# A change to a kernel

A Trainium2 kernel in Tile for eight cores. Each change is traced through the code before it is run; then its result is given, and at the end why.

## The inputs

From the reference program:

~~~python
D_MODEL = 1024
BATCH = 1
SEQ = 512
DEPTH = 2
CHUNK = 64
D_MIX = D_MODEL
N_Q_HEADS = 8
N_KV_HEADS = 2
HEAD_DIM = 64
D_ATTN = N_Q_HEADS * HEAD_DIM
D_KV = N_KV_HEADS * HEAD_DIM
WINDOW = 128
WINDOW_CHUNKS = WINDOW // CHUNK
D_CONV = D_MIX // 4
CONV_WIDTH = 31
D_SC = D_MIX // 4
SC_WIDTH = 3
N_IN = D_ATTN + 2 * D_KV + 2 * D_CONV + 3 * D_SC
D_FF = 2816
RMS_EPS = 1e-6
LN_EPS = 1e-5
NEG_INF = -1e30
kernel_name = "hybrid_conformer_shortconv_swa_sink_encoder"
_drawn_inputs = setup_float32
def setup_float32(seed: int = 0) -> dict:
    key = jax.random.key(0)
    ks = jax.random.split(key, 16)
    nrm = jax.random.normal
    f32 = jnp.float32
    x = nrm(ks[0], (BATCH, SEQ, D_MODEL), f32)
    g_norm = 1.0 + 0.02 * nrm(ks[1], (DEPTH, 3, D_MODEL), f32)
    w_ff_gate = nrm(ks[2], (DEPTH, 2, D_MODEL, D_FF), f32) * D_MODEL ** -0.5
    w_ff_up = nrm(ks[3], (DEPTH, 2, D_MODEL, D_FF), f32) * D_MODEL ** -0.5
    w_ff_down = nrm(ks[4], (DEPTH, 2, D_FF, D_MODEL), f32) * D_FF ** -0.5
    w_in = nrm(ks[5], (DEPTH, D_MODEL, N_IN), f32) * D_MODEL ** -0.5
    w_dw31 = nrm(ks[6], (DEPTH, CONV_WIDTH, D_CONV), f32) * CONV_WIDTH ** -0.5
    b_dw31 = 0.02 * nrm(ks[7], (DEPTH, D_CONV), f32)
    g_ln_conv = 1.0 + 0.02 * nrm(ks[8], (DEPTH, D_CONV), f32)
    b_ln_conv = 0.02 * nrm(ks[9], (DEPTH, D_CONV), f32)
    w_sc3 = nrm(ks[10], (DEPTH, SC_WIDTH, D_SC), f32) * SC_WIDTH ** -0.5
    sinks = 0.5 * nrm(ks[11], (DEPTH, N_Q_HEADS), f32)
    g_grp = 1.0 + 0.02 * nrm(ks[12], (DEPTH, D_MIX), f32)
    w_out = nrm(ks[13], (DEPTH, D_MIX, D_MODEL), f32) * D_MIX ** -0.5
    g_final = 1.0 + 0.02 * nrm(ks[14], (D_MODEL,), f32)
    return {"x": x, "g_norm": g_norm, "w_ff_gate": w_ff_gate, "w_ff_up": w_ff_up,
            "w_ff_down": w_ff_down, "w_in": w_in, "w_dw31": w_dw31, "b_dw31": b_dw31,
            "g_ln_conv": g_ln_conv, "b_ln_conv": b_ln_conv, "w_sc3": w_sc3, "sinks": sinks,
            "g_grp": g_grp, "w_out": w_out, "g_final": g_final}
def setup_float32(seed=0):
    import zlib
    import numpy as np
    out = dict(_drawn_inputs(seed))
    spreads = {}
    factors = {'g_ln_conv': 4.74, 'b_ln_conv': 4.794, 'sinks': 8.0, 'g_grp': 2.827, 'g_final': 2.886}
    for name, (base, spread) in spreads.items():
        noise = np.random.default_rng([zlib.crc32(name.encode()), seed]).standard_normal(out[name].shape)
        drawn = base * np.exp(spread * noise) if base else spread * noise
        out[name] = __import__('jax').numpy.asarray(drawn.astype(out[name].dtype))
    for name, factor in factors.items():
        out[name] = (out[name] * factor).astype(out[name].dtype)
    return out
def setup_inputs():
    return {k: jnp.asarray(v).astype(jnp.bfloat16) for k, v in setup_float32(0).items()}
~~~

## The kernel

This version passes the check below. Lines that stand in the diff are not repeated here, as marked.

~~~python
# ... lines 1 to 4 stand in the diff
AL = mybir.AluOpType
AF = mybir.ActivationFunctionType
BF = mybir.dt.bfloat16
# ... lines 8 to 13 stand in the diff
def input_shard_spec():
    return {
        "w_ff_gate": (None, None, None, SH),
# ... lines 17 to 40 stand in the diff
        for n in (1024, 512, 256):
            ones[n] = cst.tile([128, 128], BF, name=f"ones{n}")
            pool.memset(ones[n][:], 1.0 / n)
        one1 = cst.tile([128, 128], BF, name="one1")
        pool.memset(one1[:], 1.0)
        maskt = cst.tile([128, 128], BF, name="maskt")
# ... lines 47 to 116 stand in the diff
            y = tmp.tile([P, n], F32, name="rs_y" + tag)
            a = tmp.tile([P, n], F32, name="rs_a" + tag)
            z = tmp.tile([P, n], F32, name="rs_z" + tag)
            dve.tensor_scalar(s[:], src, float(eps), None, op0=AL.add)
            dve.tensor_scalar(y[:].bitcast(U32), s[:].bitcast(U32), 1, 0x7FFFFFFF,
                              op0=AL.logical_shift_right, op1=AL.bitwise_xor)
            dve.scalar_tensor_tensor(a[:], y[:], RS_C * RS_C, y[:], op0=AL.mult, op1=AL.mult)
            dve.tensor_tensor(a[:], a[:], s[:], op=AL.mult)
            dve.scalar_tensor_tensor(z[:], a[:], 3.0, y[:], op0=AL.subtract, op1=AL.mult)
            dve.scalar_tensor_tensor(a[:], z[:], RS_C * RS_C * 0.25, z[:], op0=AL.mult, op1=AL.mult)
# ... lines 127 to 166 stand in the diff
                    for j in range(2):
                        pe.transpose(pt[:, k, 128 * j:128 * j + 128], xn[j][:, 128 * (4 * q + k):128 * (4 * q + k) + 128], ident[:])
                for k in range(4):
                    kk = 4 * q + k
                    o = hf[h][:, :, kk, :]
                    i = pt[:, k, :].rearrange("p (b t) -> p b t", t=32)
                    if k % 2:
# ... lines 174 to 234 stand in the diff
            hw = act_p.tile([128, 8, 128], BF, name="hw")
            hc = act_p.tile([128, 8, 64], BF, name="hc")
# ... lines 237 to 271 stand in the diff
                dve.tensor_reduce(mx[:, g:g + 1], pS[g][:], axis=AX.X, op=AL.max)
            ngm = tmp.tile([128, 2], F32, name="m_ngm")
            dve.scalar_tensor_tensor(ngm[:], mx[:], -0.125, nsk[:, l, :], op0=AL.mult, op1=AL.min)
            E = tmp.tile([128, 2, 128], BF, name="m_E")
            sme = tmp.tile([128, 2], F32, name="m_sum")
            eme = tmp.tile([128, 2], F32, name="m_es")
            for g in range(2):
                act.activation(E[:, g, :], pS[g][:], AF.Exp, bias=ngm[:, g:g + 1], scale=0.125, accum_out=sme[:, g:g + 1])
                act.activation(eme[:, g:g + 1], sk[:, l, g:g + 1], AF.Exp, bias=ngm[:, g:g + 1])
            den = tmp.tile([128, 2], F32, name="m_den")
            dve.tensor_tensor(den[:], sme[:], eme[:], op=AL.add)
            dve.reciprocal(den[:], den[:])
# ... lines 284 to 335 stand in the diff
            t2 = tmp.tile([128, 2, 32], F32, name="m_t2")
            act.activation(t2[:], zn[:], AF.Tanh)
            dve.scalar_tensor_tensor(y[:, 4:6, :], t2[:], 1.0, zn[:], op0=AL.add, op1=AL.mult)
            yq = tmp.tile([128, 8, 32], BF, name="m_yq")
# ... lines 340 to 389 stand in the diff
~~~

## The check

Each version is built for the chip and then run in the instruction-level simulator with its race detector on. The run must end, and the outputs must be finite and agree with the reference within bounds. A version can fail by a data race, a semaphore race, a deadlock, NaN or inf, wrong values, a read of memory that it has not written, or a refusal by the build. The simulator fills memory that was never written with NaN and refuses most reads of bytes that still belong to an earlier tile. Tile gives a tile its slot at its first write; tiles of one tag take their slots in the order in which the code first writes them, while other ready work may be reordered; a deadlock over slots is found when the kernel is built.

## Change 1, to the kernel above

~~~diff
--- before.py
+++ after.py
@@ -1,4 +1,5 @@
 import numpy as np
+from contextlib import ExitStack
 from concourse import mybir, bass
 from concourse.masks import make_identity
 G = [list(range(8))]
@@ -8,6 +9,7 @@
 F32 = mybir.dt.float32
 U32 = mybir.dt.uint32
 AX = mybir.AxisListType
+ET = mybir.EngineType
 SH = ("core_a", "core_b", "hbm")
 FJ = [128, 128, 96]
 RS_C = 1.8348540878271592e-20
@@ -17,24 +19,103 @@
         "w_ff_up": (None, None, None, SH),
         "w_ff_down": (None, None, SH, None),
     }
+class Plan:
+    def __init__(self):
+        self.pe = 0.0
+        self.dma = 0.0
+        self.pool = 4.0
+        self.have = {}
+        self.marks = {}
+        self.loads = []
+        self.pool_q = []
+    def mark(self, k):
+        self.marks[k] = self.marks.get(k, 0) + 1
+    def pump(self):
+        while self.loads and self.dma <= self.pe + 1.0 and self.loads[0][0]():
+            _, cost, key, emit = self.loads.pop(0)
+            emit()
+            self.dma = max(self.dma, self.pe) + cost
+            if key:
+                self.have[key] = self.dma + 2.0
+        while self.pool_q and self.pool <= self.pe and self.pool_q[0][0]():
+            _, cost, emit = self.pool_q.pop(0)
+            emit()
+            self.pool = max(self.pool, self.pe) + cost
+    def exchange(self, start):
+        self.dma = max(self.dma, start) + 1.46
+        return self.dma + 0.5
+    def run(self, streams):
+        ready = [0.0] * len(streams)
+        live = set(range(len(streams)))
+        while live:
+            self.pump()
+            now = [s for s in sorted(live) if ready[s] <= self.pe]
+            if now:
+                s = now[0]
+            else:
+                s = min(live, key=lambda i: (ready[i], i))
+                self.pe = ready[s]
+                self.pump()
+            try:
+                cost, until = next(streams[s])
+            except StopIteration:
+                live.discard(s)
+                continue
+            self.pe += cost
+            ready[s] = max(until, self.pe)
 def kernel(tc, ins, outs):
     nc = tc.nc
     out = outs[0]
     pid = nc.partition_id()
     pe, dve, act, pool = nc.tensor, nc.vector, nc.scalar, nc.gpsimd
+    plan = Plan()
+    last = {}
     table = np.zeros((8, 128), np.float32)
     table[0:2, 0:64] = -1e30
     mask_tab = nc.inline_tensor(table, name="masktab")
-    from contextlib import ExitStack
     with ExitStack() as es:
         cst = es.enter_context(tc.sbuf_pool(name="cst", bufs=1))
-        ffw = es.enter_context(tc.sbuf_pool(name="ffw", bufs=2))
-        mxw = es.enter_context(tc.sbuf_pool(name="mxw", bufs=1))
         act_p = es.enter_context(tc.sbuf_pool(name="actp", bufs=2))
         tmp = es.enter_context(tc.sbuf_pool(name="tmp", bufs=2))
-        pg = es.enter_context(tc.psum_pool(name="pg", bufs=2))
-        pd = es.enter_context(tc.psum_pool(name="pd", bufs=2))
+        pf = es.enter_context(tc.psum_pool(name="pf", bufs=4))
         sm = es.enter_context(tc.psum_pool(name="sm", bufs=4))
+        wgs, wus, wds = ([cst.tile(sh, BF, name=f"{n}{i}") for i in range(2)]
+                         for n, sh in (("wg", [128, 8, 352]), ("wu", [128, 8, 352]), ("wd", [128, 3, 1024])))
+        stg = cst.tile([128, 4096], BF, name="stg")
+        xs = [stg[:, 1024 * i:1024 * i + 1024] for i in range(4)]
+        wqs = stg[:].rearrange("p (k c) -> p k c", c=512)
+        wq = cst.tile([128, 8, 512], BF, name="wq")
+        wr = cst.tile([128, 8, 1536], BF, name="wr")
+        wo = cst.tile([128, 8, 1024], BF, name="wo")
+        D = cst.tile([128, 68, 128], BF, name="D")
+        hb = [cst.tile([128, 10, 8, 32], BF, name=f"hb{h}") for h in range(2)]
+        hf = [cst.tile([128, 8, 8, 32], BF, name=f"hf{h}") for h in range(2)]
+        rv = [cst.tile([128, 8, 256], BF, name=f"rv{h}") for h in range(2)]
+        frt = cst.tile([64, 8, 1024], BF, name="frt")
+        fr = [frt[0:32], frt[32:64]]
+        xr = [cst.tile([128, 8, 32], F32, name=f"xr{h}") for h in range(2)]
+        for i in range(4):
+            nc.sync.dma_start(out=xs[i], in_=ins["x"][0, 128 * i:128 * i + 128, :])
+        xo = tmp.tile([64, 1024], BF, name="xo", bufs=1)
+        va = cst.tile([96, 128], BF, name="va")
+        vb = cst.tile([124, 128], BF, name="vb")
+        dq = nc.scalar.dma_start
+        dq(out=va[0:48, :], in_=ins["g_norm"].rearrange("l i (k p) -> (l i k) p", p=128))
+        for h in range(2):
+            dq(out=xo[32 * h:32 * h + 32, :], in_=ins["x"][0, bass.ds(256 * h + 32 * pid, 32), :])
+        dq(out=vb[:], in_=ins["w_dw31"].rearrange("l t (k p) -> (l t k) p", p=128))
+        dq(out=va[48:56, :], in_=ins["g_final"].rearrange("(k p) -> k p", p=128))
+        for l in range(2):
+            dq(out=va[56 + 8 * l:60 + 8 * l, :].rearrange("t (g d) -> t g d", g=2),
+               in_=ins["g_grp"][l, 0:512].rearrange("(g t d) -> t g d", g=2, d=64))
+            dq(out=va[60 + 8 * l:64 + 8 * l, :], in_=ins["g_grp"][l, 512:1024].rearrange("(k p) -> k p", p=128))
+        dq(out=va[72:76, :], in_=ins["b_dw31"].rearrange("l (k p) -> (l k) p", p=128))
+        dq(out=va[76:80, :], in_=ins["g_ln_conv"].rearrange("l (k p) -> (l k) p", p=128))
+        dq(out=va[80:84, :], in_=ins["b_ln_conv"].rearrange("l (k p) -> (l k) p", p=128))
+        dq(out=va[84:96, :], in_=ins["w_sc3"].rearrange("l t (k p) -> (l t k) p", p=128))
+        skb = cst.tile([128, 2, 2], BF, name="skb")
+        for t in range(4):
+            dq(out=skb[32 * t:32 * t + 32], in_=ins["sinks"].rearrange("l (g t) -> t l g", t=4)[t:t + 1].broadcast_to([32, 2, 2]))
         ident = cst.tile([128, 128], BF, name="ident")
         make_identity(nc, ident[:])
         ones = {}
@@ -47,70 +128,16 @@
         pool.memset(maskt[:], 0.0)
         for p0 in (0, 64):
             pool.dma_start(out=maskt[p0:p0 + 1, :], in_=mask_tab[bass.ds(pid, 1), :])
-        xst = mxw.tile([128, 4, 1024], BF, name="stg")
-        xs = [xst[:, i] for i in range(4)]
-        for i in range(4):
-            nc.sync.dma_start(out=xs[i], in_=ins["x"][0, 128 * i:128 * i + 128, :])
-        xo = tmp.tile([64, 1024], BF, name="xo", bufs=1)
-        def load_ff(l, i):
-            wg = ffw.tile([128, 8, 352], BF, name="wg")
-            wu = ffw.tile([128, 8, 352], BF, name="wu")
-            wd = ffw.tile([128, 3, 1024], BF, name="wd")
-            nc.sync.dma_start(out=wg[:], in_=ins["w_ff_gate"][l, i].rearrange("(k p) c -> p k c", p=128))
-            nc.sync.dma_start(out=wu[:], in_=ins["w_ff_up"][l, i].rearrange("(k p) c -> p k c", p=128))
-            nc.sync.dma_start(out=wd[:, 0:2], in_=ins["w_ff_down"][l, i, 0:256].rearrange("(k p) c -> p k c", p=128))
-            nc.sync.dma_start(out=wd[0:96, 2], in_=ins["w_ff_down"][l, i, 256:352])
-            return wg, wu, wd
-        def load_mix(l):
-            wqs = mxw.tile([128, 8, 512], BF, name="stg")
-            wq = mxw.tile([128, 8, 512], BF, name="wq")
-            wr = mxw.tile([128, 8, 1536], BF, name="wr")
-            wo = mxw.tile([128, 8, 1024], BF, name="wo")
-            nc.sync.dma_start(out=wqs[:], in_=ins["w_in"][l, :, 0:512].rearrange("(k p) c -> p k c", p=128))
-            for c in range(3):
-                nc.sync.dma_start(out=wr[:, :, 512 * c:512 * c + 512],
-                                  in_=ins["w_in"][l, :, 512 + 512 * c:1024 + 512 * c].rearrange("(k p) c -> p k c", p=128))
-            for g in range(2):
-                nc.sync.dma_start(out=wo[64 * g:64 * g + 64, 0:4, :],
-                                  in_=ins["w_out"][l, 256 * g:256 * g + 256, :].rearrange("(t d) c -> d t c", d=64))
-            nc.sync.dma_start(out=wo[:, 4:8, :], in_=ins["w_out"][l, 512:1024, :].rearrange("(k p) c -> p k c", p=128))
-            for k in range(8):
-                dve.tensor_copy(wq[:, k, :].rearrange("p (t g d) -> p g t d", g=2, d=64),
-                                wqs[:, k, :].rearrange("p (g t d) -> p g t d", g=2, d=64))
-            return wq, wr, wo
-        W = load_ff(0, 0)
-        va = cst.tile([96, 128], BF, name="va")
-        vb = cst.tile([124, 128], BF, name="vb")
-        dq = nc.scalar.dma_start
-        dq(out=va[0:48, :], in_=ins["g_norm"].rearrange("l i (k p) -> (l i k) p", p=128))
-        for h in range(2):
-            dq(out=xo[32 * h:32 * h + 32, :], in_=ins["x"][0, bass.ds(256 * h + 32 * pid, 32), :])
-        dq(out=va[48:56, :], in_=ins["g_final"].rearrange("(k p) -> k p", p=128))
-        for l in range(2):
-            dq(out=va[56 + 8 * l:60 + 8 * l, :].rearrange("t (g d) -> t g d", g=2),
-               in_=ins["g_grp"][l, 0:512].rearrange("(g t d) -> t g d", g=2, d=64))
-            dq(out=va[60 + 8 * l:64 + 8 * l, :], in_=ins["g_grp"][l, 512:1024].rearrange("(k p) -> k p", p=128))
-        dq(out=va[72:76, :], in_=ins["b_dw31"].rearrange("l (k p) -> (l k) p", p=128))
-        dq(out=va[76:80, :], in_=ins["g_ln_conv"].rearrange("l (k p) -> (l k) p", p=128))
-        dq(out=va[80:84, :], in_=ins["b_ln_conv"].rearrange("l (k p) -> (l k) p", p=128))
-        dq(out=va[84:96, :], in_=ins["w_sc3"].rearrange("l t (k p) -> (l t k) p", p=128))
-        dq(out=vb[:], in_=ins["w_dw31"].rearrange("l t (k p) -> (l t k) p", p=128))
-        skb = cst.tile([128, 2, 2], BF, name="skb")
-        for t in range(4):
-            dq(out=skb[32 * t:32 * t + 32], in_=ins["sinks"].rearrange("l (g t) -> t l g", t=4)[t:t + 1].broadcast_to([32, 2, 2]))
+        pool.memset(hb[0][:, 0:2], 0.0)
         cv = cst.tile([128, 224], F32, name="cv")
-        pst = sm.tile([128, 2, 128], BF, name="ps")
-        pe.transpose(pst[:, 0, 0:96], va[:], ident[0:96, 0:96])
-        pe.transpose(pst[:, 1, 0:124], vb[:], ident[0:124, 0:124])
-        dve.tensor_copy(cv[:, 0:96], pst[:, 0, 0:96])
-        dve.tensor_scalar(cv[:, 96:220], pst[:, 1, 0:124], 0.5, None, op0=AL.mult)
-        dve.tensor_scalar(cv[:, 76:84], cv[:, 76:84], 0.5, None, op0=AL.mult)
         nsk = cst.tile([128, 2, 2], F32, name="nsk")
-        dve.tensor_scalar(nsk[:], skb[:], -1.0, None, op0=AL.mult)
         sk = cst.tile([128, 2, 2], F32, name="sk")
-        dve.tensor_copy(sk[:], skb[:])
+        def mm(*a, **k):
+            last["pe"] = pe.matmul(*a, **k)
         def gcol(r, n=8):
             return cv[:, r:r + n]
+        def bc(ap, n):
+            return ap.unsqueeze(2).broadcast_to([ap.shape[0], ap.shape[1], n])
         def rsqrt4(src, eps, n, tag):
             P = src.shape[0]
             s = tmp.tile([P, n], F32, name="rs_s" + tag)
@@ -127,40 +154,111 @@
             dve.tensor_tensor(a[:], a[:], s[:], op=AL.mult)
             dve.scalar_tensor_tensor(y[:], a[:], 3.0, z[:], op0=AL.subtract, op1=AL.mult)
             return y, 0.25 * RS_C
-        def bc(ap, n):
-            return ap.unsqueeze(2).broadcast_to([ap.shape[0], ap.shape[1], n])
-        def norm_send(xr, grow, dst):
-            sq = tmp.tile([128, 8, 32], BF, name="n_sq")
-            act.activation(sq[:], xr[:], AF.Square)
-            xg = tmp.tile([128, 8, 32], F32, name="n_xg")
-            dve.tensor_tensor(xg[:], xr[:], bc(gcol(grow), 32), op=AL.mult)
-            ps = sm.tile([128, 32], F32, name="ps")
+        def mid(ap, n):
+            return ap.unsqueeze(1).broadcast_to([ap.shape[0], n, ap.shape[1]])
+        SYNC = mybir.DependencyInfo(mybir.DependencyClass.Sync, mybir.DependencyReason.DATA)
+        def load(dst, src):
+            def emit():
+                i = nc.sync.dma_start(out=dst, in_=src)
+                if "pe" in last:
+                    tc.add_manual_dep(i.ins, last["pe"].ins.name, SYNC, reason="pace")
+            return emit
+        def add_load(gate, cost, key, dst, src):
+            plan.loads.append((gate, cost, key, load(dst, src)))
+        def yes():
+            return True
+        def count(k, n=2):
+            return lambda: plan.marks.get(k, 0) >= n
+        def add_ff(l, i, gate):
+            s = (2 * l + i) % 2
+            for k in (0, 4):
+                for w, n in ((wgs, "w_ff_gate"), (wus, "w_ff_up")):
+                    add_load(gate, 1.15, f"gu{l}{i}", w[s][:, k:k + 4],
+                             ins[n][l, i, 128 * k:128 * k + 512].rearrange("(k p) c -> p k c", p=128))
+            for j in range(3):
+                add_load(gate, 0.75, f"dn{l}{i}", wds[s][0:FJ[j], j], ins["w_ff_down"][l, i, 128 * j:128 * j + FJ[j]])
+        def add_win(l, gate):
+            for k in (0, 4):
+                add_load(gate, 1.6, f"q{l}", wqs[:, k:k + 4],
+                         ins["w_in"][l, 128 * k:128 * k + 512, 0:512].rearrange("(k p) c -> p k c", p=128))
+            for c in range(6):
+                add_load(gate, 1.6, f"r{l}", wr[:, :, 256 * c:256 * c + 256],
+                         ins["w_in"][l, :, 512 + 256 * c:768 + 256 * c].rearrange("(k p) c -> p k c", p=128))
+        def add_wout(l, gate):
+            for g in range(2):
+                add_load(gate, 1.6, f"o{l}", wo[64 * g:64 * g + 64, 0:4, :],
+                         ins["w_out"][l, 256 * g:256 * g + 256, :].rearrange("(t d) c -> d t c", d=64))
+            for k in (4, 6):
+                add_load(gate, 1.6, f"o{l}", wo[:, k:k + 2, :],
+                         ins["w_out"][l, 128 * k:128 * k + 256, :].rearrange("(k p) c -> p k c", p=128))
+        def arrived(key):
+            return lambda: key in plan.have and plan.have[key] + 0.5 <= plan.pe
+        def both(a, b):
+            return lambda: a() and b()
+        def add_perm(l, gate):
+            def one(k):
+                def emit():
+                    pool.tensor_copy(wq[:, k, :].rearrange("p (t g d) -> p g t d", g=2, d=64),
+                                     wqs[:, k, :].rearrange("p (g t d) -> p g t d", g=2, d=64))
+                    if k == 7:
+                        plan.have[f"p{l}"] = plan.pool + 1.0
+                return emit
             for k in range(8):
-                pe.matmul(ps[:], ones[1024][:], sq[:, k, :], start=(k == 0), stop=(k == 7))
-            r, f = rsqrt4(ps[:], 1e-6, 32, "n")
-            dve.scalar_tensor_tensor(dst, xg[:], f, r[:].unsqueeze(1).broadcast_to([128, 8, 32]),
-                                     op0=AL.mult, op1=AL.mult)
-        hb = [cst.tile([128, 10, 8, 32], BF, name=f"hb{h}") for h in range(2)]
-        hf = [cst.tile([128, 8, 8, 32], BF, name=f"hf{h}") for h in range(2)]
-        rv = [cst.tile([128, 8, 256], BF, name=f"rv{h}") for h in range(2)]
-        frt = cst.tile([64, 8, 1024], BF, name="frt")
-        fr = [frt[0:32], frt[32:64]]
-        pool.memset(hb[0][:, 0:2], 0.0)
-        xr = [cst.tile([128, 8, 32], F32, name=f"xr{h}") for h in range(2)]
-        pso = sm.tile([128, 8, 64], BF, name="ps")
-        for k in range(8):
-            pe.transpose(pso[:, k, :], xo[:, 128 * k:128 * k + 128], ident[0:64, 0:64])
-        for h in range(2):
-            dve.tensor_copy(xr[h][:], pso[:, :, 32 * h:32 * h + 32])
-        for h in range(2):
+                plan.pool_q.append((gate, 1.07, one(k)))
+        def add_diag(l, gate):
+            def one(i):
+                w = cv[:, 96 + 62 * l + i:97 + 62 * l + i] if i < 62 else cv[:, 22 + 6 * l + i:23 + 6 * l + i]
+                def emit():
+                    pool.tensor_scalar(D[:, i, :], ident[:], w, None, op0=AL.mult)
+                    if i == 67:
+                        plan.have[f"D{l}"] = plan.pool + 0.5
+                return emit
+            for i in range(68):
+                plan.pool_q.append((gate, 0.3, one(i)))
+        add_ff(0, 0, yes)
+        add_win(0, count("pro"))
+        add_wout(0, count("pro"))
+        add_ff(0, 1, count("pro"))
+        add_ff(1, 0, count("ff00"))
+        add_win(1, count("proj0"))
+        add_wout(1, count("mix0"))
+        add_ff(1, 1, count("ff01"))
+        add_diag(0, count("vec", 1))
+        add_perm(0, arrived("q0"))
+        add_diag(1, count("mix0"))
+        add_perm(1, arrived("q1"))
+        def need(*keys):
+            while any(k not in plan.have for k in keys):
+                yield 0.0, plan.pe + 0.5
+            yield 0.0, max(plan.have[k] for k in keys)
+        def vectors():
+            pst = sm.tile([128, 2, 128], BF, name="ps")
+            pe.transpose(pst[:, 0, 0:96], va[:], ident[0:96, 0:96])
+            pe.transpose(pst[:, 1, 0:124], vb[:], ident[0:124, 0:124])
+            dve.tensor_copy(cv[:, 0:96], pst[:, 0, 0:96])
+            dve.tensor_scalar(cv[:, 96:220], pst[:, 1, 0:124], 0.5, None, op0=AL.mult)
+            dve.tensor_scalar(cv[:, 76:84], cv[:, 76:84], 0.5, None, op0=AL.mult)
+            dve.tensor_scalar(nsk[:], skb[:], -1.0, None, op0=AL.mult)
+            dve.tensor_copy(sk[:], skb[:])
+            plan.mark("vec")
+        def own_x():
+            pso = sm.tile([128, 8, 64], BF, name="ps")
+            for k in range(8):
+                pe.transpose(pso[:, k, :], xo[:, 128 * k:128 * k + 128], ident[0:64, 0:64])
+            for h in range(2):
+                dve.tensor_copy(xr[h][:], pso[:, :, 32 * h:32 * h + 32])
+        def prologue(h):
             ss = tmp.tile([128, 2], F32, name="p_ss")
             xn = [xs[2 * h], xs[2 * h + 1]]
             junk = tmp.tile([128, 1024], BF, name="p_junk", bufs=1)
             for j in range(2):
-                act.activation(junk[:], xs[2 * h + j], AF.Square, scale=1.0 / 32, accum_out=ss[:, j:j + 1])
+                act.activation(junk[:], xn[j], AF.Square, scale=1.0 / 32, accum_out=ss[:, j:j + 1])
             r, f = rsqrt4(ss[:], 1e-6, 2, "p")
             for j in range(2):
-                dve.tensor_scalar(xn[j], xs[2 * h + j], r[:, j:j + 1], f, op0=AL.mult, op1=AL.mult)
+                dve.tensor_scalar(xn[j], xn[j], r[:, j:j + 1], f, op0=AL.mult, op1=AL.mult)
+            yield 0.0, 6.0 + h
+            if h == 0:
+                vectors()
             for q in range(2):
                 pt = sm.tile([128, 4, 256], BF, name="ps")
                 for k in range(4):
@@ -174,61 +272,75 @@
                         dve.tensor_scalar(o, i, cv[:, kk:kk + 1], None, op0=AL.mult)
                     else:
                         act.activation(o, i, AF.Copy, scale=cv[:, kk:kk + 1])
-        def ff(h, hT, W, cc, sem):
-            wg, wu, wd = W
+            if h == 1:
+                own_x()
+            plan.mark("pro")
+            yield 1.2, plan.pe + 1.2 + 1.0
+        def ff(l, i, h, cc, sem):
+            s = (2 * l + i) % 2
+            wg, wu, wd = wgs[s], wus[s], wds[s]
+            hT = hf[h]
+            yield from need(f"gu{l}{i}")
             aT = act_p.tile([128, 3, 256], BF, name="aT")
             for j in range(3):
                 M = FJ[j]
-                ps = pg.tile([128, 2, 256], F32, name="pgu")
+                ps = pf.tile([128, 2, 256], F32, name="pf")
                 for e, w in enumerate((wg, wu)):
                     for k in range(8):
-                        pe.matmul(ps[0:M, e, :].rearrange("p (b t) -> p b t", t=32), w[:, k, 128 * j:128 * j + M],
-                                  hT[:, :, k, :], start=(k == 0), stop=(k == 7))
+                        mm(ps[0:M, e, :].rearrange("p (b t) -> p b t", t=32), w[:, k, 128 * j:128 * j + M],
+                           hT[:, :, k, :], start=(k == 0), stop=(k == 7))
+                    if e == 0:
+                        yield 1.05, 0
                 th = tmp.tile([128, 256], F32, name="f_th")
                 t1 = tmp.tile([128, 256], F32, name="f_t1")
                 act.activation(th[0:M], ps[0:M, 0, :], AF.Tanh, scale=0.5)
                 dve.scalar_tensor_tensor(t1[0:M], th[0:M], 1.0, ps[0:M, 1, :], op0=AL.add, op1=AL.mult)
                 dve.tensor_tensor(aT[0:M, j, :], t1[0:M], ps[0:M, 0, :], op=AL.mult)
+                yield 1.05, (plan.pe + 1.05 + 1.5 if j == 2 else 0)
+            yield from need(f"dn{l}{i}")
             snd = act_p.tile([128, 8, 256], BF, name="snd")
             sv = snd[:].rearrange("p s (d t) -> p d s t", t=32)
             for d2 in range(4):
-                ps = pd.tile([128, 2, 256], F32, name="pdn")
+                ps = pf.tile([128, 2, 256], F32, name="pf")
                 for e in range(2):
                     dt = 2 * d2 + e
                     for j in range(3):
-                        pe.matmul(ps[:, e, :], wd[0:FJ[j], j, 128 * dt:128 * dt + 128], aT[0:FJ[j], j, :],
-                                  start=(j == 0), stop=(j == 2))
+                        mm(ps[:, e, :], wd[0:FJ[j], j, 128 * dt:128 * dt + 128], aT[0:FJ[j], j, :],
+                           start=(j == 0), stop=(j == 2))
                 for e in range(2):
                     act.activation(sv[:, 2 * d2 + e], ps[:, e, :].rearrange("p (s t) -> p s t", t=32), AF.Copy)
+                if d2 < 3:
+                    yield 0.8, 0
+            plan.mark(f"ff{l}{i}")
             n = cc.remote_dma_broadcast_einops(rv[h][:], snd[:], remote_sem=sem, rearrange="R P S F -> S P R F")
             cc.wait_inc(sem, n, acquire=[rv[h][:]])
-        def reduce_x(h):
+            yield 0.8, plan.exchange(plan.pe + 0.8 + 1.2)
             ps = sm.tile([128, 256], F32, name="ps")
             for r in range(8):
-                pe.matmul(ps[:], ident[:], rv[h][:, r, :], start=(r == 0), stop=(r == 7))
+                mm(ps[:], ident[:], rv[h][:, r, :], start=(r == 0), stop=(r == 7))
             dve.scalar_tensor_tensor(xr[h][:], ps[:].rearrange("p (d t) -> p d t", t=32), 0.25, xr[h][:],
                                      op0=AL.mult, op1=AL.add)
-        def gather(cc, sem, dst, dtile, src):
+            yield 1.0, 0
+        def norm(h, grow, dst):
+            sq = tmp.tile([128, 8, 32], BF, name="n_sq")
+            act.activation(sq[:], xr[h][:], AF.Square)
+            xg = tmp.tile([128, 8, 32], F32, name="n_xg")
+            dve.tensor_tensor(xg[:], xr[h][:], bc(gcol(grow), 32), op=AL.mult)
+            yield 0.0, plan.pe + 1.0
+            ps = sm.tile([128, 32], F32, name="ps")
+            for k in range(8):
+                mm(ps[:], ones[1024][:], sq[:, k, :], start=(k == 0), stop=(k == 7))
+            r, f = rsqrt4(ps[:], 1e-6, 32, "n")
+            dve.scalar_tensor_tensor(dst, xg[:], f, mid(r[:], 8), op0=AL.mult, op1=AL.mult)
+        def gather(cc, sem, dst, src):
             n = cc.remote_dma_broadcast_einops(dst, src, remote_sem=sem, repeat="R p f -> S p R f")
-            cc.wait_inc(sem, n, acquire=[dtile])
-        def norm_gather(h, grow, cc, sem, dst, dtile):
+            cc.wait_inc(sem, n, acquire=[dst])
+        def norm_gather(h, grow, cc, sem, dst):
             hs = act_p.tile([128, 256], BF, name="hs")
-            norm_send(xr[h], grow, hs[:].rearrange("p (d t) -> p d t", t=32))
-            gather(cc, sem, dst, dtile, hs[:])
-        def build_diag(l):
-            D = mxw.tile([128, 68, 128], BF, name="D")
-            for i in range(68):
-                if i < 62:
-                    w = cv[:, 96 + 62 * l + i:97 + 62 * l + i]
-                else:
-                    w = cv[:, 84 + 6 * l + i - 62:85 + 6 * l + i - 62]
-                if i % 3:
-                    act.activation(D[:, i, :], ident[:], AF.Copy, scale=w)
-                else:
-                    dve.tensor_scalar(D[:, i, :], ident[:], w, None, op0=AL.mult)
-            return D
-        def mix(l, h, MW, D):
-            wq, wr, wo = MW
+            yield from norm(h, grow, hs[:].rearrange("p (d t) -> p d t", t=32))
+            gather(cc, sem, dst, hs[:])
+            yield 0.25, plan.exchange(plan.pe + 0.25 + 2.8)
+        def mix(l, h):
             b = hb[h]
             if h == 1:
                 dve.tensor_copy(b[:, 0:2], hb[0][:, 8:10])
@@ -237,35 +349,36 @@
             key0 = nc.s_assert_within(pid & 6, 0, 6)
             dve.tensor_copy(hw[:].rearrange("p k (b t) -> p b k t", t=32), b[:, bass.ds(key0, 4)])
             act.activation(hc[:].rearrange("p k (b t) -> p b k t", t=32), b[:, bass.ds(1 + pid, 2)], AF.Copy)
+            yield 0.0, plan.pe + 0.9
+            yield from need(f"p{l}", f"r{l}")
             p1 = sm.tile([128, 256], F32, name="ps")
             for t in range(4):
                 for k in range(8):
-                    pe.matmul(p1[:, 32 * t:32 * t + 32], wq[:, k, 128 * t:128 * t + 128], hc[:, k, 32:64],
-                              start=(k == 0), stop=(k == 7))
+                    mm(p1[:, 32 * t:32 * t + 32], wq[:, k, 128 * t:128 * t + 128], hc[:, k, 32:64],
+                       start=(k == 0), stop=(k == 7))
             for k in range(8):
-                pe.matmul(p1[:, 128:256], wr[:, k, 0:128], hw[:, k, :], start=(k == 0), stop=(k == 7))
+                mm(p1[:, 128:256], wr[:, k, 0:128], hw[:, k, :], start=(k == 0), stop=(k == 7))
             qk = tmp.tile([128, 256], BF, name="m_qk")
             act.activation(qk[:], p1[:], AF.Copy)
-            p2 = sm.tile([128, 192], F32, name="ps")
-            for k in range(8):
-                pe.matmul(p2[:, 0:128], hw[:, k, :], wr[:, k, 128:256], start=(k == 0), stop=(k == 7))
-            for c in range(2):
+            yield 1.4, 0
+            pa = sm.tile([128, 4, 64], F32, name="ps")
+            for i, c0 in enumerate([256, 384, 512, 640]):
                 for k in range(8):
-                    pe.matmul(p2[:, 128 + 32 * c:160 + 32 * c], wr[:, k, 768 + 128 * c:896 + 128 * c], hc[:, k, 32:64],
-                              start=(k == 0), stop=(k == 7))
-            vs = tmp.tile([128, 128], BF, name="m_v")
-            dve.tensor_copy(vs[:], p2[:, 0:128])
-            sbs = tmp.tile([128, 2, 32], F32, name="m_sb")
-            dve.tensor_copy(sbs[:], p2[:, 128:192].rearrange("p (c t) -> p c t", t=32))
+                    mm(pa[:, i, :], wr[:, k, c0:c0 + 128], hc[:, k, :], start=(k == 0), stop=(k == 7))
+            th = tmp.tile([128, 2, 64], F32, name="m_th")
+            act.activation(th[:], pa[:, 2:4, :], AF.Tanh, scale=0.5)
+            zp = tmp.tile([128, 4, 64], BF, name="m_zp")
+            dve.scalar_tensor_tensor(zp[:, 0:2, :], th[:], 1.0, pa[:, 0:2, :], op0=AL.add, op1=AL.mult)
+            yield 1.1, 0
             pS = []
             for g in range(2):
                 p = sm.tile([128, 128], F32, name="ps")
                 lo = 64 * g
                 if h == 0:
-                    pe.matmul(p[:], one1[lo:lo + 64, :], maskt[lo:lo + 64, :], start=True, stop=False)
+                    mm(p[:], one1[lo:lo + 64, :], maskt[lo:lo + 64, :], start=True, stop=False)
                 for t in range(4):
-                    pe.matmul(p[32 * t:32 * t + 32, :], qk[lo:lo + 64, 32 * t:32 * t + 32], qk[lo:lo + 64, 128:256],
-                              start=(h == 1), stop=True, tile_position=(lo, 32 * t))
+                    mm(p[32 * t:32 * t + 32, :], qk[lo:lo + 64, 32 * t:32 * t + 32], qk[lo:lo + 64, 128:256],
+                       start=(h == 1), stop=True, tile_position=(lo, 32 * t))
                 pS.append(p)
             mx = tmp.tile([128, 2], F32, name="m_mx")
             for g in range(2):
@@ -284,52 +397,72 @@
             Pn = tmp.tile([128, 2, 128], BF, name="m_P")
             for g in range(2):
                 dve.tensor_scalar(Pn[:, g, :], E[:, g, :], den[:, g:g + 1], None, op0=AL.mult)
+            tP = plan.pe + 0.5 + 2.6
+            yield 0.5, 0
+            pc = sm.tile([128, 320], F32, name="ps")
+            pcv = pc[:, 0:256].rearrange("p (i t) -> p i t", t=64)
+            for i, c0 in enumerate([1024, 1152, 1280, 1408]):
+                for k in range(8):
+                    mm(pcv[:, i, :], wr[:, k, c0:c0 + 128], hc[:, k, :], start=(k == 0), stop=(k == 7))
+            for c in range(2):
+                for k in range(8):
+                    mm(pc[:, 256 + 32 * c:288 + 32 * c], wr[:, k, 768 + 128 * c:896 + 128 * c], hc[:, k, 32:64],
+                       start=(k == 0), stop=(k == 7))
+            scs = tmp.tile([128, 2, 64], F32, name="m_sc")
+            act.activation(scs[:], pcv[:, 0:2, :], AF.Copy)
+            dve.tensor_tensor(zp[:, 2:4, :], scs[:], pcv[:, 2:4, :], op=AL.mult)
+            sbs = tmp.tile([128, 2, 32], F32, name="m_sb")
+            act.activation(sbs[:], pc[:, 256:320].rearrange("p (c t) -> p c t", t=32), AF.Copy)
+            yield 1.5, 0
+            p2 = sm.tile([128, 128], F32, name="ps")
+            for k in range(8):
+                mm(p2[:], hw[:, k, :], wr[:, k, 128:256], start=(k == 0), stop=(k == 7))
+            vs = tmp.tile([128, 128], BF, name="m_v")
+            act.activation(vs[:], p2[:], AF.Copy)
+            plan.mark(f"proj{l}")
+            yield 0.55, 0
+            yield from need(f"D{l}")
+            pz = sm.tile([128, 4, 32], F32, name="ps")
+            y = tmp.tile([128, 8, 32], F32, name="m_y")
+            for c in range(2):
+                for t in range(31):
+                    mm(pz[:, c, :], D[:, 2 * t + c, :], zp[:, c, 2 + t:34 + t], start=(t == 0), stop=(t == 30))
+            for c in range(2):
+                for t in range(3):
+                    mm(pz[:, 2 + c, :], D[:, 62 + 2 * t + c, :], zp[:, 2 + c, 30 + t:62 + t], start=(t == 0), stop=(t == 2))
+            zb = tmp.tile([128, 2, 32], BF, name="m_zb")
+            dve.tensor_tensor(zb[:], pz[:, 0:2, :], bc(gcol(72 + 2 * l, 2), 32), op=AL.add)
+            dve.tensor_tensor(y[:, 6:8, :], pz[:, 2:4, :], sbs[:], op=AL.mult)
+            tz = plan.pe + 1.9 + 0.4
+            yield 1.9, tP
             pT = sm.tile([128, 2, 128], BF, name="ps")
             for g in range(2):
                 pe.transpose(pT[:, g, :], Pn[:, g, :], ident[:])
             PT = tmp.tile([128, 2, 128], BF, name="m_PT")
-            dve.tensor_copy(PT[:], pT[:])
-            pO = sm.tile([128, 128], F32, name="ps")
-            for g in range(2):
-                pe.matmul(pO[64 * g:64 * g + 64, :], vs[:, 64 * g:64 * g + 64], PT[:, g, :], start=True, stop=True,
-                          tile_position=(0, 64 * g))
-            y = tmp.tile([128, 8, 32], F32, name="m_y")
-            act.activation(y[:, 0:4, :], pO[:].rearrange("p (t q) -> p t q", q=32), AF.Copy)
-            pc = sm.tile([128, 8, 64], F32, name="ps")
-            cols = [256, 384, 512, 640, 1024, 1152, 1280, 1408]
-            for i, c0 in enumerate(cols):
-                for k in range(8):
-                    pe.matmul(pc[:, i, :], wr[:, k, c0:c0 + 128], hc[:, k, :], start=(k == 0), stop=(k == 7))
-            th = tmp.tile([128, 2, 64], F32, name="m_th")
-            act.activation(th[:], pc[:, 2:4, :], AF.Tanh, scale=0.5)
-            zp = tmp.tile([128, 4, 64], BF, name="m_zp")
-            dve.scalar_tensor_tensor(zp[:, 0:2, :], th[:], 1.0, pc[:, 0:2, :], op0=AL.add, op1=AL.mult)
-            scs = tmp.tile([128, 2, 64], F32, name="m_sc")
-            act.activation(scs[:], pc[:, 4:6, :], AF.Copy)
-            dve.tensor_tensor(zp[:, 2:4, :], scs[:], pc[:, 6:8, :], op=AL.mult)
-            pz = sm.tile([128, 4, 32], F32, name="ps")
-            for c in range(2):
-                for t in range(31):
-                    pe.matmul(pz[:, c, :], D[:, 2 * t + c, :], zp[:, c, 2 + t:34 + t], start=(t == 0), stop=(t == 30))
-            for c in range(2):
-                for t in range(3):
-                    pe.matmul(pz[:, 2 + c, :], D[:, 62 + 2 * t + c, :], zp[:, 2 + c, 30 + t:62 + t], start=(t == 0), stop=(t == 2))
-            dve.tensor_tensor(y[:, 6:8, :], pz[:, 2:4, :], sbs[:], op=AL.mult)
-            zb = tmp.tile([128, 2, 32], BF, name="m_zb")
-            dve.tensor_tensor(zb[:], pz[:, 0:2, :], bc(gcol(72 + 2 * l, 2), 32), op=AL.add)
+            act.activation(PT[:], pT[:], AF.Copy)
+            tO = plan.pe + 0.15 + 0.6
+            yield 0.15, tz
             pm = sm.tile([128, 32], F32, name="ps")
             for c in range(2):
-                pe.matmul(pm[:], ones[256][:], zb[:, c, :], start=(c == 0), stop=(c == 1))
+                mm(pm[:], ones[256][:], zb[:, c, :], start=(c == 0), stop=(c == 1))
             zc = tmp.tile([128, 2, 32], F32, name="m_zc")
-            dve.tensor_tensor(zc[:], zb[:], pm[:].unsqueeze(1).broadcast_to([128, 2, 32]), op=AL.subtract)
+            dve.tensor_tensor(zc[:], zb[:], mid(pm[:], 2), op=AL.subtract)
             zq = tmp.tile([128, 2, 32], BF, name="m_zq")
             act.activation(zq[:], zc[:], AF.Square)
+            tq = plan.pe + 0.06 + 0.8
+            yield 0.06, tO
+            pO = sm.tile([128, 128], F32, name="ps")
+            for g in range(2):
+                mm(pO[64 * g:64 * g + 64, :], vs[:, 64 * g:64 * g + 64], PT[:, g, :], start=True, stop=True,
+                   tile_position=(0, 64 * g))
+            act.activation(y[:, 0:4, :], pO[:].rearrange("p (t q) -> p t q", q=32), AF.Copy)
+            yield 0.15, tq
             pv = sm.tile([128, 32], F32, name="ps")
             for c in range(2):
-                pe.matmul(pv[:], ones[256][:], zq[:, c, :], start=(c == 0), stop=(c == 1))
+                mm(pv[:], ones[256][:], zq[:, c, :], start=(c == 0), stop=(c == 1))
             r, f = rsqrt4(pv[:], 1e-5, 32, "n")
             zn = tmp.tile([128, 2, 32], F32, name="m_zn")
-            dve.scalar_tensor_tensor(zn[:], zc[:], f, r[:].unsqueeze(1).broadcast_to([128, 2, 32]), op0=AL.mult, op1=AL.mult)
+            dve.scalar_tensor_tensor(zn[:], zc[:], f, mid(r[:], 2), op0=AL.mult, op1=AL.mult)
             for c in range(2):
                 dve.tensor_scalar(zn[:, c, :], zn[:, c, :], cv[:, 76 + 2 * l + c:77 + 2 * l + c],
                                   cv[:, 80 + 2 * l + c:81 + 2 * l + c], op0=AL.mult, op1=AL.add)
@@ -340,50 +473,61 @@
             act.activation(yq[:], y[:], AF.Square)
             yg = tmp.tile([128, 8, 32], F32, name="m_yg")
             dve.tensor_tensor(yg[:], y[:], bc(gcol(56 + 8 * l), 32), op=AL.mult)
+            yield 0.06, plan.pe + 3.8
             pr = sm.tile([128, 3, 32], F32, name="ps")
             grp = [(0, 4, 512), (4, 2, 256), (6, 2, 256)]
             for gi, (s0, n, cnt) in enumerate(grp):
                 for i in range(n):
-                    pe.matmul(pr[:, gi, :], ones[cnt][:], yq[:, s0 + i, :], start=(i == 0), stop=(i == n - 1))
+                    mm(pr[:, gi, :], ones[cnt][:], yq[:, s0 + i, :], start=(i == 0), stop=(i == n - 1))
             r, f = rsqrt4(pr[:].rearrange("p g t -> p (g t)"), 1e-6, 96, "g")
             yb = tmp.tile([128, 8, 32], BF, name="m_yb")
             for gi, (s0, n, cnt) in enumerate(grp):
                 dve.scalar_tensor_tensor(yb[:, s0:s0 + n, :], yg[:, s0:s0 + n, :], f,
-                                         r[:, 32 * gi:32 * gi + 32].unsqueeze(1).broadcast_to([128, n, 32]),
-                                         op0=AL.mult, op1=AL.mult)
+                                         mid(r[:, 32 * gi:32 * gi + 32], n), op0=AL.mult, op1=AL.mult)
+            yield 0.25, plan.pe + 2.9
+            yield from need(f"o{l}")
             pw = sm.tile([128, 8, 32], F32, name="ps")
             for dt in range(8):
                 for k in range(8):
-                    pe.matmul(pw[:, dt, :], wo[:, k, 128 * dt:128 * dt + 128], yb[:, k, :], start=(k == 0), stop=(k == 7))
+                    mm(pw[:, dt, :], wo[:, k, 128 * dt:128 * dt + 128], yb[:, k, :], start=(k == 0), stop=(k == 7))
             dve.tensor_tensor(xr[h][:], xr[h][:], pw[:], op=AL.add)
+            plan.mark(f"mix{l}")
+            yield 1.75, 0
+        def final(h, cc, sem):
+            hs = act_p.tile([128, 256], BF, name="hs")
+            yield from norm(h, 48, hs[:].rearrange("p (d t) -> p d t", t=32))
+            yield 0.25, plan.pe + 0.25 + 2.3
+            pt = sm.tile([32, 1024], BF, name="ps")
+            for k in range(8):
+                pe.transpose(pt[:, 128 * k:128 * k + 128], hs[:, 32 * k:32 * k + 32], ident[:])
+            fst = act_p.tile([64, 1024], BF, name="fs")
+            fs = fst[32 * h:32 * h + 32]
+            dve.tensor_copy(fs[:, 0:512], pt[:, 0:512])
+            act.activation(fs[:, 512:1024], pt[:, 512:1024], AF.Copy)
+            gather(cc, sem, fr[h], fs)
+            nc.sync.dma_start(out=out[0, 256 * h:256 * h + 256, :].rearrange("(r t) c -> t r c", t=32), in_=fr[h])
+            yield 0.6, 0
         with tc.collective(replica_groups=G, shared_outs=[t[:] for t in (*hb, *hf, *rv)] + fr, sems=24) as cc:
-            sems = iter(cc.sems)
-            for l in range(2):
-                MW = load_mix(l)
-                D = build_diag(l)
-                for h in range(2):
-                    ff(h, hf[h], W, cc, next(sems))
-                    reduce_x(h)
-                    norm_gather(h, 24 * l + 8, cc, next(sems), hb[h][:, 2:10].rearrange("p b k t -> p b (k t)"), hb[h][:, 2:10])
-                W = load_ff(l, 1)
-                for h in range(2):
-                    mix(l, h, MW, D)
-                    norm_gather(h, 24 * l + 16, cc, next(sems), hf[h][:].rearrange("p b k t -> p b (k t)"), hf[h][:])
-                W2 = load_ff(1, 0) if l == 0 else None
-                for h in range(2):
-                    ff(h, hf[h], W, cc, next(sems))
-                    reduce_x(h)
+            sems = list(cc.sems)
+            def stream(h):
+                it = iter(sems[12 * h:12 * h + 12])
+                hfv = hf[h][:].rearrange("p b k t -> p b (k t)")
+                hbv = hb[h][:, 2:10].rearrange("p b k t -> p b (k t)")
+                yield from prologue(h)
+                for l in range(2):
+                    yield from ff(l, 0, h, cc, next(it))
+                    yield from norm_gather(h, 24 * l + 8, cc, next(it), hbv)
+                    plan.mark(f"h{l}{h}")
+                    if h == 1:
+                        while f"h{l}0" not in plan.marks:
+                            yield 0.0, plan.pe + 0.5
+                    yield from mix(l, h)
+                    yield from norm_gather(h, 24 * l + 16, cc, next(it), hfv)
+                    yield from ff(l, 1, h, cc, next(it))
                     if l == 0:
-                        norm_gather(h, 24, cc, next(sems), hf[h][:].rearrange("p b k t -> p b (k t)"), hf[h][:])
+                        yield from norm_gather(h, 24, cc, next(it), hfv)
                     else:
-                        hs = act_p.tile([128, 256], BF, name="hs")
-                        norm_send(xr[h], 48, hs[:].rearrange("p (d t) -> p d t", t=32))
-                        pf = sm.tile([32, 1024], BF, name="ps")
-                        for k in range(8):
-                            pe.transpose(pf[:, 128 * k:128 * k + 128], hs[:, 32 * k:32 * k + 32], ident[:])
-                        fst = act_p.tile([64, 1024], BF, name="fs")
-                        fs = fst[32 * h:32 * h + 32]
-                        dve.tensor_copy(fs, pf[:])
-                        gather(cc, next(sems), fr[h], frt[32 * h:32 * h + 32], fs)
-                        nc.sync.dma_start(out=out[0, 256 * h:256 * h + 256, :].rearrange("(r t) c -> t r c", t=32), in_=fr[h])
-                W = W2
+                        yield from final(h, cc, next(it))
+            with tc.manual_schedule(engines={ET.PE, ET.Activation, ET.DVE, ET.Pool, ET.SP}):
+                plan.run([stream(0), stream(1)])
+            assert not plan.loads and not plan.pool_q, (len(plan.loads), len(plan.pool_q))
~~~

### Trace

1. The hunks in order.
- Imports and `Plan`: a build-time clock (`pe`, `dma`, `pool`) that decides when loads, Pool work and stream segments are emitted.
- Pools: `ffw` and `mxw` become fixed `cst` tiles (`wgs`, `wus`, `wds`, `stg`, `wq`, `wr`, `wo`, `D`). PSUM `pg` 2 + `pd` 2 become `pf` 4.
- Constant loads move up; `xs` and `wqs` are views of `stg`.
- Helpers: `mm` records the last matmul, and `load` adds a dependency on it. The permutation and the diagonals move to Pool.
- `prologue`, `ff`, `norm`, `mix` and `final` become generators; `mix` is reordered.
- Driver: two streams interleave under `tc.manual_schedule`, with 12 semaphores set aside for each.

2. Space. The moved weights take the same bytes as before: gate, up and down 2 × (5632 + 5632 + 6144) = 34816 per partition, plus stg, wq, wr, wo and D at their old single copies. No growth. PSUM is `pf` 4 + `sm` 4 = 8 banks; [128,2,256] F32 is 2048 bytes, one bank, and `pc` is 320 × 4 = 1280 bytes. It fits.

3. Do fixed weight buffers lose data? Tile orders by emission, so an overwrite must be emitted after the last old read.
- Set 0 is reused by ff(1,0): gate `count("ff00")`, two marks, each placed after the `wd` matmuls.
- Set 1 is reused by ff(1,1): gate `ff01`, the same.
- `stg`: `add_win(0, count("pro"))` follows both prologues' transposes. The second load waits for two `proj0` marks, and each stream got past `need("p0")` first, so all eight copies out of `wqs` are already emitted.
- `wr`: gate `proj0`; the `p2` matmuls are its last reader and precede the mark.
- `wo` and `D`: gate `mix0`, after `pw`.
- `wq`: perm 1 waits for `q1`, itself after `proj0`.
All hold.

4. A sharper question: `plan.have[key]` is set by the first of several loads with one key, and `need` reads it once. Can a consumer be emitted before the remaining loads? That would read unwritten weights. The clock for gu00 (four loads at 1.15):
- pe 0: load 1, dma 1.15. Both prologues run their first part, ready at 6 and 7.
- pe 6: load 2, dma 7.15. Stream 0 runs `vectors` and its transposes; pe 7.2.
- pe 7.2: load 3, dma 8.35, and the first diagonal. Stream 1 runs; pe 8.4, `pro` = 2.
- pe 8.4: load 4, dma 9.55, have 11.55. Only now does stream 0 reach `need("gu00")`, so it waits until 11.55.
All four loads precede the first matmul.

5. Same question for dn00: loads 1 and 2 go out at pe 9.4 and load 3 at 11.55, before the gate matmuls even start. Safe. Then q0 goes at 11.55 and 13.65, and r0 at 14.7, 16.8, 17.85, 19.95, 21.55. Stream 0's exchange pushes dma to about 25.8, and the sixth r0 goes at about 25.25. Stream 0 is ready again only at 26.3 and still has `norm_gather` before `mix`. Safe.

6. Later keys. `pump` emits about one Pool item per call, since `pool = max(pool, pe) + cost`. Perm 0 sits behind 68 diagonals, so `p0` comes at roughly pe 55 to 60, with the streams polling 0.5 at a time. Each poll also pumps loads: o0 (6.4), ff01 (6.85) and ff10 (6.85) after about 27 are all out by about 51 even with exchanges. Hence o0, gu01 and gu10 are complete before use. `arrived("q0")` cannot fire half-loaded, because perm 0 is queued behind those diagonals.

7. Layer 1, the middle and last trips. r1 starts after two `proj0` marks and needs about 13 plus exchanges. `p1` lies behind 68 diagonals gated on two `mix0` marks plus eight copies, at least 28 later, so r1 and q1 are out first. o1 follows r1 and is read at the end of mix 1. gu11 needs both `ff01` marks; stream 1 gets the PE whenever stream 0 waits on exchanges or on `p1`, so its ff01 precedes stream 0's mix 1 and gu11's four loads fall within the wait. These late times are estimates, not an exact count. The closing `assert` likely holds.

8. Slots in program order. Could two streams hold more tiles than `bufs`? `sm` tiles are written and drained between yields in every segment (`p1`, `pa`, both `pS`, `pc`, `p2`, `pz` and the rest). A `pf` tile lives over the yield at `e == 0`, at most one per stream, of four. `hw`, `hc`, `m_zp`, `m_qk`, `m_v`, `m_P`, `m_y`, `hs`, `aT`, `snd` live across yields, one per stream, of two. The `rs_*` results are consumed in the segment that makes them. No slot wait points forward.

9. Semaphores and collectives. Per stream: five in layer 0 and five in layer 1, 10 of its 12, each used once. Every core emits the same order, and each send precedes its wait, so no crossed wait. The new `acquire=[dst]` names the same bytes as the old view of `hb[h][:, 2:10]`, `hf[h]` or the `frt` half. `dve.tensor_copy(b[:, 0:2], hb[0][:, 8:10])` follows `h{l}0`, marked after stream 0's gather. Stream 1's copy also comes well before stream 0's layer 1 gather, since stream 0 stalls on `p0`.

10. Manual dependency. `add_manual_dep(i.ins, last["pe"].ins.name, ...)` ties a load to an already emitted matmul; read as the load waiting for it, every edge points backward. The load queue then waits in order, without a cycle.

11. Operands. Pool's diagonals and copies touch only SBUF, as the Trainium skill's PSUM page requires of GpSimd. DVE instructions take at most one PSUM tensor: `zp[:, 2:4]` from `scs` and `pcv`, `y[:, 6:8]` from `pz` and `sbs`. `22 + 6*l + i` equals the old `84 + 6*l + i - 62`. `cv` is written by `vectors` before the first diagonal, whose gate is the `vec` mark. `va` rows 0 to 95 and all of `vb` are loaded. `xr` is written by `own_x` in stream 1's prologue, before stream 0's first sum.

12. PSUM accumulation. The Trainium skill says a new first matmul clears the bits of its bank in the quadrants written. In `ff`, group e = 0 is complete before the yield, and the other stream writes another tile's bank, so no open group is cut. `pz` and `pc` groups run one after another.

13. Weighing. The riskiest new access is the weight read behind a key set by the first of several loads. For gu00 the line `yield 0.0, max(plan.have[k] for k in keys)` is reached only after load 4, and later keys have slack behind the slow Pool queue. No fault remains on the printed lines. The residue is the unprinted behaviour of the manual schedule and the estimated late clock. The forecast is a pass.

Verdict before the run: it passes the check (chance of passing: 79 in 100).

### Result

The version passed the check.

## Why change 1 passed

A near version read memory that it had not written, or went out of bounds:

~~~text
concourse.bass_interp.WorkerFailure: Worker process crashed during simulation: 1 (exit code 1), 2 (exit code 1), 3 (exit code 1), 4 (exit code 1), 5 (exit code 1), 6 (exit code 1), 7 (exit code 1), 8 (exit code 1)
Worker 1 raised RuntimeError: Attempt to read data for sbuf tensor cv_179 (id: 36) accessed memory that's uninitialized
(The other workers' errors are in this exception's `raised`, and on stderr.)
~~~

From that version to this one:

~~~diff
--- before.py
+++ after.py
@@ -224,5 +224,5 @@
         add_wout(1, count("mix0"))
         add_ff(1, 1, count("ff01"))
-        add_diag(0, yes)
+        add_diag(0, count("vec", 1))
         add_perm(0, arrived("q0"))
         add_diag(1, count("mix0"))
@@ -241,4 +241,5 @@
             dve.tensor_scalar(nsk[:], skb[:], -1.0, None, op0=AL.mult)
             dve.tensor_copy(sk[:], skb[:])
+            plan.mark("vec")
         def own_x():
             pso = sm.tile([128, 8, 64], BF, name="ps")
~~~

The place most easily broken is the first read of `cv`. The tile is only declared before the streams run, and its bytes come from `vectors()`, called inside `prologue(0)` after `yield 0.0, 6.0 + h`. The diagonals read it from a separate queue that `pump` empties by the planner's clock.

With `add_diag(0, yes)`, that clock beats the writer. `self.pool` starts at 4.0. Once both prologues have yielded, `run` sets `pe` to 6.0 and calls `self.pump()` before `next(streams[s])`. Since 4.0 <= 6.0, diagonal 0 is emitted, reading `cv[:, 96:97]`, while `dve.tensor_scalar(cv[:, 96:220], ...)` comes only in the following `next`. The near run's message names `cv_179` as uninitialized. Column 96 as the bytes read is likely, because the message names only the tensor.

`add_diag(0, count("vec", 1))` with `plan.mark("vec")` at the end of `vectors()` holds the queue until the writes are emitted. The first diagonal then goes out at `pe` 7.2. The Pool queue is served from its head, so the other diagonals and the `wq` copies stay behind it too.

The deciding rule comes from the code and the message: for an item in a separate queue, a planner time orders nothing against a write not yet emitted; a gate set after the writer does. Tile tracks dependencies from accesses already traced.

On a chip. No chip run of this version is shown, and a pass in the simulator leaves that open.

The trace in hindsight. The forecast was right. Step 11 decided it: "`cv` is written by `vectors` before the first diagonal, whose gate is the `vec` mark". Step 4's clock agrees, with the first diagonal at 7.2. Step 13 ranked the weight keys as riskier, yet the near run broke on the `cv` gate.

One figure is off. Step 6 puts `p0` at roughly `pe` 55 to 60, but `pump` emits at most one Pool item per call, so the last of the 68 diagonals goes out only at about 56. The eight copies at 1.07 each follow, and `plan.have["p0"]` comes to about 66. That only widens the slack step 6 relies on. Recounted: load 4 of `gu00` at 8.4 gives 9.55 + 2.0 = 11.55; the fifth and sixth `r0` loads go out at 21.55 and 25.25; each stream uses 10 of its 12 semaphores.

Steps 6 and 7 rested on estimated late times, and step 10 on a reading of the manual dependency. The pass settles that no unwritten weight was read and no cycle arose in this build and simulation.

To carry over. When a build-time planner emits work from a separate queue, check that each item's gate is marked after the emission of whatever writes its operands, because an estimated start time does not order a read behind a write emitted later.
